# A change to a kernel

A Trainium2 kernel in Tile for eight cores. Each change is traced through the code before it is run; then its result is given, and at the end why.

## The inputs

From the reference program:

~~~python
D_MODEL = 2048
BATCH = 1
SEQ = 256
DEPTH = 2
N_A = DEPTH // 2
N_B = DEPTH - N_A
N_META = 16
CONV_WIDTH = 3
HEAD_DIM = 128
N_HEADS = D_MODEL // HEAD_DIM
D_FF = ((8 * D_MODEL // 3 + 255) // 256) * 256
BLOCK = 128
PAD = BLOCK - N_META
EPS = 1e-6
NEG = -1e30
kernel_name = "yoco_shortconv_forgetting_attn_meta"
_drawn_inputs = setup_float32
def setup_float32(seed: int = 0) -> dict:
    key = jax.random.key(0)
    ks = jax.random.split(key, 24)
    D, F, H, Dh = D_MODEL, D_FF, N_HEADS, HEAD_DIM
    nrm = lambda k, shape, s: jax.random.normal(k, shape, jnp.float32) * s
    gain = lambda k, shape: 1.0 + nrm(k, shape, 0.02)
    out_s = 0.5 / math.sqrt(DEPTH)
    return {
        "x": nrm(ks[0], (BATCH, SEQ, D), 1.0),
        "meta": nrm(ks[1], (N_META, D), 1.0),
        "a_norm": gain(ks[2], (N_A, D)),
        "a_w_in": nrm(ks[3], (N_A, D, 3 * D), D ** -0.5),
        "a_conv": nrm(ks[4], (N_A, CONV_WIDTH, D), CONV_WIDTH ** -0.5),
        "a_w_out": nrm(ks[5], (N_A, D, D), D ** -0.5 * out_s),
        "kv_norm": gain(ks[6], (D,)),
        "w_kv": nrm(ks[7], (D, 2 * H * Dh), D ** -0.5),
        "k_norm": gain(ks[8], (Dh,)),
        "w_f": nrm(ks[9], (D, H), D ** -0.5),
        "b_f": 3.0 + nrm(ks[10], (H,), 0.5),
        "b_norm": gain(ks[11], (N_B, D)),
        "b_w_q": nrm(ks[12], (N_B, D, H * Dh), D ** -0.5),
        "b_q_norm": gain(ks[13], (N_B, Dh)),
        "b_w_o": nrm(ks[14], (N_B, H * Dh, D), D ** -0.5 * out_s),
        "ffn_norm": gain(ks[15], (DEPTH, D)),
        "ffn_w_gu": nrm(ks[16], (DEPTH, D, 2 * F), D ** -0.5),
        "ffn_w_down": nrm(ks[17], (DEPTH, F, D), F ** -0.5 * out_s),
    }
def setup_float32(seed=0):
    import zlib
    import numpy as np
    out = dict(_drawn_inputs(seed))
    spreads = {}
    factors = {'a_norm': 4.59,
     'kv_norm': 47.873,
     'k_norm': 53.11,
     'w_f': 3.758,
     'b_norm': 59.705,
     'b_q_norm': 56.218,
     'ffn_norm': 26.143,
     'b_f': 28.552}
    for name, (base, spread) in spreads.items():
        noise = np.random.default_rng([zlib.crc32(name.encode()), seed]).standard_normal(out[name].shape)
        drawn = base * np.exp(spread * noise) if base else spread * noise
        out[name] = __import__('jax').numpy.asarray(drawn.astype(out[name].dtype))
    for name, factor in factors.items():
        out[name] = (out[name] * factor).astype(out[name].dtype)
    return out
def setup_inputs():
    return {k: jnp.asarray(v).astype(jnp.bfloat16) for k, v in setup_float32(0).items()}
~~~

## The kernel

This version passes the check below.

~~~python
import contextlib
import math
import concourse.bass as bass
from concourse import mybir
BF, F16, F32 = mybir.dt.bfloat16, mybir.dt.float16, mybir.dt.float32
ACT = mybir.ActivationFunctionType
ALU = mybir.AluOpType
AX = mybir.AxisListType
SYNC = mybir.DependencyInfo(mybir.DependencyClass.Sync, mybir.DependencyReason.DATA)
NOSYNC = mybir.DependencyInfo(mybir.DependencyClass.NoSync, mybir.DependencyReason.DATA)
ORDER = (3, 4, 0, 1, 2)
GROUPS = [list(range(8))]
MESH = ("core_a", "core_b", "hbm")
D, L, S, FF = 2048, 272, 256, 5632
FC = FF // 8
EPS = 1e-6
NEG = -1e30
HS = 8
GS = 5
AS = 6
RS2 = 4
def input_shard_spec():
    return {
        "a_conv": (None, None, MESH),
        "a_w_out": (None, None, MESH),
        "w_f": (None, MESH),
        "b_f": (MESH,),
        "b_w_q": (None, None, MESH),
        "b_w_o": (None, None, MESH),
        "ffn_norm": (None, MESH),
        "ffn_w_down": (None, None, MESH),
    }
def kernel(tc, ins, outs):
    nc = tc.nc
    out = outs[0]
    V, A, P, T, SP = nc.vector, nc.scalar, nc.gpsimd, nc.tensor, nc.sync
    with contextlib.ExitStack() as es:
        es.enter_context(tc.manual_schedule(engines={mybir.EngineType.PE, mybir.EngineType.SP, mybir.EngineType.DVE, mybir.EngineType.Activation}))
        const = es.enter_context(tc.sbuf_pool(name="const", bufs=1))
        wp = es.enter_context(tc.sbuf_pool(name="wp", bufs=1))
        agp = es.enter_context(tc.sbuf_pool(name="agp", bufs=1))
        res = es.enter_context(tc.sbuf_pool(name="res", bufs=1))
        tmp = es.enter_context(tc.sbuf_pool(name="tmp", bufs=2))
        ps = es.enter_context(tc.psum_pool(name="ps", bufs=1))
        def mm_ps(name):
            return ps.tile([128, 512], F32, name=name, tag="mm", bufs=6)
        def aux_ps(name, dt=F32, n=512):
            return ps.tile([128, n], dt, name=name, tag="aux", bufs=2)
        last_silu = []
        def lnexp_tables():
            i = A.preload_act_table_set("natural_log_exp_and_others")
            if last_silu:
                tc.add_manual_dep(i.ins, last_silu[-1].ins.name, NOSYNC, reason="table order")
            return i
        xt = [wp.tile([128, D], BF, name=f"xt{t}", tag=f"wd{t}") for t in range(2)]
        mt = wp.tile([16, D], BF, name="mt", tag="wd2")
        rows0 = const.tile([16, 128], BF, name="rows0")
        A.dma_start(out=rows0[:], in_=ins["a_norm"][0].rearrange("(k p) -> k p", p=128))
        A.dma_start(out=mt[:], in_=ins["meta"][:, :])
        tab = lnexp_tables()
        def load_x(q):
            for t in range(2):
                SP.dma_start(out=xt[t][:, 512 * q : 512 * q + 512], in_=ins["x"][0, 128 * t : 128 * t + 128, 512 * q : 512 * q + 512])
        load_x(0)
        pid = nc.sync.partition_id()
        load_x(1)
        issued, gate = [], []
        def hold(op):
            gate.append(op)
        def load(t, src, pieces=1):
            n = t.shape[1]
            for i in range(pieces):
                lo, hi = n * i // pieces, n * (i + 1) // pieces
                d = SP.dma_start(out=t[:, lo:hi], in_=src[:, lo:hi])
                if len(issued) >= 4:
                    tc.add_manual_dep(d.ins, issued[-4].ins.name, SYNC, reason="loads in flight")
                while gate:
                    tc.add_manual_dep(d.ins, gate.pop().ins.name, SYNC, reason="exchange first")
                issued.append(d)
        def w256(name):
            return wp.tile([128, 8, 256], BF, name=name, tag="w256", bufs=10)
        def load256(src, name, off=None, flat=False):
            v = src.rearrange("(a r p) c -> p a r c" if flat else "(r a p) c -> p a r c", r=8, a=2)
            r = []
            for a in range(2):
                t = w256(f"{name}{a}")
                load(t[:], v[:, a] if off is None else v[:, a, :, bass.ds(off, 256)], 2)
                r.append(t)
            return r
        COLS = ((384, 256), (0, 384))
        gus, downs = [{}, {}], [{}, {}]
        def load_gum(l):
            v = ins["ffn_w_gu"][l].rearrange("(r a p) c -> p a r c", r=8, a=2)
            for a in range(2):
                t = gus[l]["m", a] = wp.tile([128, 8, 128], BF, name=f"gum{l}{a}", tag=f"gum{a}")
                for x in range(2):
                    load(t[:, :, 64 * x : 64 * x + 64], v[:, a, :, bass.ds(pid * FC + (x * FF + 640), 64)])
        def load_gu(l, gi, a, parts=(0, 1)):
            v = ins["ffn_w_gu"][l].rearrange("(r a p) c -> p a r c", r=8, a=2)
            c0, cw = COLS[gi]
            if 0 in parts:
                gus[l][gi, a] = wp.tile([128, 8, 2, cw], BF, name=f"gu{l}{gi}{a}", tag=f"gu{gi}{a}")
            t = gus[l][gi, a]
            for x in parts:
                load(t[:, :, x, :], v[:, a, :, bass.ds(pid * FC + (x * FF + c0), cw)], 2 + gi)
        def load_downm(l):
            m = downs[l]["m"] = wp.tile([128, 4, 256], BF, name=f"wdm{l}", tag="wdm")
            vm = ins["ffn_w_down"][l].rearrange("(j b q) c -> b q j c", b=2, q=FC)
            for b in range(2):
                load(m[b * 64 : b * 64 + 64], vm[b, 640:704])
        def load_down(l, k):
            v = ins["ffn_w_down"][l].rearrange("(r q) c -> q r c", q=FC)
            t = downs[l][k] = wp.tile([128, 8, 256], BF, name=f"wd{l}{k}", tag=f"wd{k}")
            load(t[:], v[128 * ORDER[k] : 128 * ORDER[k] + 128], 2)
        wide = const.tile([128, 512], BF, name="wide")
        V.memset(wide[:], 1.0)
        def keep_warm(n):
            p = mm_ps("warm")
            for _ in range(n):
                T.matmul(p[:], wide[:, 0:128], wide[:], start=True, stop=True)
        keep_warm(7)
        idf = const.tile([128, 128], F32, name="idf")
        V.memset(idf[:], 1.0)
        P.affine_select(idf[:], idf[:], [[-1, 128]], ALU.is_equal, 0.0, base=0, channel_multiplier=1)
        idb = const.tile([128, 128], BF, name="idb")
        V.tensor_copy(idb[:], idf[:])
        ones = const.tile([128, 128], BF, name="ones")
        V.memset(ones[:], 1.0)
        ones32 = const.tile([128, 128], F32, name="ones32")
        V.memset(ones32[:], 1.0)
        zrow = const.tile([2, L], F32, name="zrow")
        P.memset(zrow[:], 0.0)
        def cvec(val, name):
            t = const.tile([128, 1], F32, name=name)
            V.memset(t[:], val)
            return t
        eps_c = cvec(EPS, "eps_c")
        rs2_c = cvec(RS2 * math.log(2.0), "rs2_c")
        hs_c = cvec(HS * math.log(2.0), "hs_c")
        hn_c = cvec(EPS * EPS * 4.0**-RS2, "hn_c")
        hn8 = const.tile([8, 128], BF, name="hn8")
        V.memset(hn8[:], 128.0 / D * 4.0**-RS2)
        qs_c = cvec(-0.5 * math.log(128.0), "qs_c")
        u_pad = [res.tile([128, 2 + L], F32, name=f"u{a}") for a in range(2)]
        for a in range(2):
            V.memset(u_pad[a][:, 0:2], 0.0)
        def ag_tile(name, n=L, dt=F16):
            return agp.tile([128, 8, n], dt, name=name, tag="ag", bufs=6)
        def stat_tiles(name, n):
            return (
                agp.tile([8, 2, n], BF, name=f"{name}_all", tag="st", bufs=2),
                agp.tile([1, 2, n], BF, name=f"{name}_row", tag="str", bufs=2),
            )
        def stat_row(sqs, row, n, warm):
            p = aux_ps("stat_ps")
            for a in range(2):
                if warm:
                    keep_warm(4)
                T.matmul(p[0:1, :n], ones[:, 0:1], sqs[a], start=a == 0, stop=a == 1)
            A.copy(row[:, 0, :], p[0:1, :n])
            V.tensor_sub(row[:, 1, :], p[0:1, :n], row[:, 0, :])
            if warm:
                keep_warm(3)
        def send(cc, k, dst, src):
            inc = cc.remote_dma_broadcast_einops(dst, src, remote_sem=cc.sems[k], repeat="R p f -> S p R f")
            cc.wait_inc(cc.sems[k], inc, acquire=[dst])
        def send_rows(cc, k, dst, src):
            inc = cc.remote_dma_broadcast_einops(dst, src, remote_sem=cc.sems[k], repeat="R p t f -> S (R p) t f")
            cc.wait_inc(cc.sems[k], inc, acquire=[dst])
        def rsqrt(dst, src, n, mean, bias=None, dep=None):
            t = tmp.tile([128, L], F32, name="lnt", tag="fc")
            i = A.activation(t[:, :n], src, ACT.Ln, bias=eps_c[:], scale=1.0 / mean)
            if dep is not None:
                tc.add_manual_dep(i.ins, dep.ins.name, NOSYNC, reason="table order")
            A.activation(dst, t[:, :n], ACT.Exp, bias=0.0 if bias is None else bias[:], scale=-0.5)
        def rs_tile(st, n, name, bias=None, dep=None):
            p = aux_ps("rs_ps")
            for t in range(2):
                T.matmul(p[:, :n], ones[0:8, :], st[:, t, :], start=t == 0, stop=t == 1)
            r = tmp.tile([128, L], F32, name=name, tag="rs")
            rsqrt(r[:, :n], p[:, :n], n, D, bias, dep)
            return r
        def half_mm(p, w, col, rhs, a, n, off=0, first=None, last=None):
            first = a == 0 if first is None else first
            last = a == 1 if last is None else last
            for r in range(8):
                T.matmul(p[:, :n], w[a][:, r, col : col + 128], rhs[a][:, r, off : off + n], start=first and r == 0, stop=last and r == 7)
        w_in = ins["a_w_in"][0]
        wc = [w256("wc0"), w256("wc1")]
        for q in range(4):
            v = w_in[512 * q : 512 * q + 512, bass.ds(pid * 256 + D, 256)].rearrange("(r p) c -> p r c", p=128)
            load(wc[q // 2][:, 4 * (q % 2) : 4 * (q % 2) + 4], v)
            if q == 0:
                load_x(2)
                load_x(3)
        rows = const.tile([44, 128], BF, name="rows")
        SP.dma_start(out=rows[0:6, :], in_=ins["a_conv"][0].rearrange("j (a p) -> (j a) p", p=128))
        SP.dma_start(out=rows[6:10, :], in_=ins["ffn_norm"].rearrange("l (a p) -> (l a) p", p=128))
        SP.dma_start(out=rows[10:26, :], in_=ins["kv_norm"].rearrange("(k p) -> k p", p=128))
        SP.dma_start(out=rows[26:42, :], in_=ins["b_norm"][0].rearrange("(k p) -> k p", p=128))
        SP.dma_start(out=rows[42:43, :], in_=ins["k_norm"][:].unsqueeze(0))
        SP.dma_start(out=rows[43:44, :], in_=ins["b_q_norm"][0].unsqueeze(0))
        wh = load256(w_in, "wh", pid * 256 + 2 * D, True)
        xs = const.tile([128, 2, 256], BF, name="xs")
        hs = const.tile([16, 256], BF, name="hs")
        SP.dma_start(out=xs[:], in_=ins["x"][0, :, bass.ds(pid * 256, 256)].rearrange("(t p) c -> p t c", p=128))
        SP.dma_start(out=hs[:], in_=ins["meta"][:, bass.ds(pid * 256, 256)])
        wb = load256(w_in, "wb", pid * 256, True)
        wo1 = load256(ins["a_w_out"][0], "wo1")
        load_gum(0)
        a_ps = aux_ps("a_ps", BF, 1024)
        T.transpose(a_ps[:, 0:16], rows0[:], idb[0:16, 0:16])
        an = const.tile([128, 16], F32, name="an")
        V.tensor_copy(an[:], a_ps[:, 0:16])
        xa = [ag_tile(f"xa{i}") for i in range(2)]
        pc = [mm_ps("pc0"), mm_ps("pc1")]
        ss = const.tile([128, 3, 2], F32, name="ss")
        junk = wp.tile([128, 2, 1024], BF, name="junk", tag="wd3")
        def in_mm(p, w, m, k):
            i, r = k // 8, k % 8
            T.matmul(p[:, :L], w[i][:, r, 128 * m : 128 * m + 128], xa[i][:, r, :], start=k == 0, stop=k == 15)
        m_ps = aux_ps("m_ps", BF, 1024)
        for k in range(16):
            T.transpose(m_ps[:, 16 * k : 16 * k + 16], mt[:, 128 * k : 128 * k + 128], idb[0:16, 0:16])
        for i in range(2):
            V.tensor_mul(
                xa[i][:, :, 0:16],
                m_ps[:, 128 * i : 128 * i + 128].rearrange("p (k t) -> p k t", t=16),
                an[:, 8 * i : 8 * i + 8].unsqueeze(2).to_broadcast([128, 8, 16]),
            )
        for r in range(10):
            if r < 8:
                xT = ps.tile([128, 2, 512], BF, name="xT", tag="mm", bufs=6)
                for a in range(2):
                    c = slice(128 * (2 * r + a), 128 * (2 * r + a) + 128)
                    for t in range(2):
                        T.transpose(xT[:, a, 128 * t : 128 * t + 128], xt[t][:, c], idb[:])
                k = 2 * r
                V.tensor_scalar_mul(xa[k // 8][:, k % 8, 16:], xT[:, 0, :S], an[:, k : k + 1])
                A.mul(xa[k // 8][:, k % 8 + 1, 16:], xT[:, 1, :S], an[:, k + 1 : k + 2])
                if r in (1, 5):
                    i = r // 4
                    A.activation(junk[0:16, 0], mt[:, 1024 * i : 1024 * i + 1024], ACT.Square, accum_out=ss[0:16, 2, i : i + 1])
                if r in (3, 6):
                    i = r // 4
                    c = slice(1024 * i, 1024 * i + 1024)
                    A.activation(junk[:, 0], xt[0][:, c], ACT.Square, accum_out=ss[:, 0, i : i + 1])
                    V.scalar_tensor_tensor(junk[:, 1], xt[1][:, c], 1.0, xt[1][:, c], ALU.mult, ALU.mult, accum_out=ss[:, 1, i : i + 1])
            if r >= 2:
                for k in (2 * r - 4, 2 * r - 3):
                    for m in range(2):
                        in_mm(pc[m], wc, m, k)
        ga = [ag_tile(f"ga{a}") for a in range(2)]
        hog = [None, None]
        with tc.collective(replica_groups=GROUPS, shared_outs=[ga[0][:], ga[1][:]], sems=2) as cc:
            ph = [mm_ps("ph0"), mm_ps("ph1")]
            for k in range(16):
                in_mm(ph[0], wh, 0, k)
            V.tensor_add(ss[:, 0:2, 0], ss[:, 0:2, 0], ss[:, 0:2, 1])
            V.tensor_add(ss[0:16, 2, 0:1], ss[0:16, 2, 0:1], ss[0:16, 2, 1:2])
            rs_ps = aux_ps("rs_ps")
            for t in range(2):
                d = tmp.tile([128, 128], F32, name="d", tag="fa")
                V.tensor_scalar_mul(d[:], idf[:], ss[:, t, 0:1])
                T.matmul(rs_ps[:, 16 + 128 * t : 144 + 128 * t], ones32[:], d[:], start=True, stop=True)
            d = tmp.tile([16, 16], F32, name="dm", tag="z0", bufs=1)
            V.tensor_scalar_mul(d[:], idf[0:16, 0:16], ss[0:16, 2, 0:1])
            T.matmul(rs_ps[:, 0:16], ones32[0:16, :], d[:], start=True, stop=True)
            lnt = tmp.tile([128, L], F32, name="lnt", tag="fc")
            A.activation(lnt[:], rs_ps[:, :L], ACT.Ln, bias=eps_c[:], scale=1.0 / D)
            rsq = tmp.tile([128, L], F32, name="rsq", tag="fb")
            A.activation(rsq[:], lnt[:], ACT.Exp, scale=-1.0)
            rs = tmp.tile([128, L], F32, name="rs0", tag="rs")
            A.activation(rs[:], lnt[:], ACT.Exp, scale=-0.5)
            vecs_ps = aux_ps("vecs_ps", BF, 1024)
            T.transpose(vecs_ps[:, 0:44], rows[:], idb[0:44, 0:44])
            vec = const.tile([128, 44], F32, name="vec")
            V.tensor_copy(vec[:], vecs_ps[:, 0:44])
            convw = const.tile([128, 6], F32, name="convw")
            V.tensor_scalar_mul(convw[:], vec[:, 0:6], 2.0**-GS)
            ffng = const.tile([128, 4], F32, name="ffng")
            V.tensor_scalar_mul(ffng[:], vec[:, 6:10], 2.0**-HS)
            ffns = const.tile([128, 4], F32, name="ffns")
            V.tensor_scalar_mul(ffns[:], vec[:, 6:10], 2.0 ** (GS - HS))
            for k in range(16):
                in_mm(ph[1], wh, 1, k)
            cvs = [tmp.tile([128, L], F32, name=f"cv{m}", tag="fc") for m in range(2)]
            crs = [tmp.tile([128, L], F32, name=f"c{m}", tag="fa") for m in range(2)]
            for m in range(2):
                V.tensor_mul(crs[m][:], pc[m][:, :L], rsq[:])
            for m in range(2):
                V.tensor_mul(u_pad[m][:, 2:], ph[m][:, :L], crs[m][:])
                A.mul(cvs[m][:], u_pad[m][:, 0:L], convw[:, m : m + 1])
            for j in (1, 2):
                for m in range(2):
                    V.scalar_tensor_tensor(
                        cvs[m][:], u_pad[m][:, j : j + L], convw[:, 2 * j + m : 2 * j + m + 1], cvs[m][:], ALU.mult, ALU.add
                    )
            for m in range(2):
                V.tensor_mul(cvs[m][:], cvs[m][:], rs[:, :L])
            for m in range(2):
                p = mm_ps("pb")
                for k in range(16):
                    in_mm(p, wb, m, k)
                g = tmp.tile([128, L], F16, name="g", tag="hg")
                g_op = V.tensor_mul(g[:], p[:, :L], cvs[m][:])
                send(cc, m, ga[m][:], g[:])
            idh = const.tile([128, 128], F16, name="idh")
            A.copy(idh[:], idf[:])
            tri = const.tile([128, 128], BF, name="tri")
            P.memset(tri[:], 0.0)
            P.affine_select(tri[:], tri[:], [[-1, 128]], ALU.is_ge, NEG, base=0, channel_multiplier=1)
            sel = const.tile([66, 2, 128], BF, name="sel")
            P.memset(sel[:], 0.0)
            for i in range(3):
                P.affine_select(sel[:], sel[:], [[-1, 2], [0, 128]], ALU.not_equal, -1.0, base=-32 * i, channel_multiplier=1)
            cum3 = const.tile([66, L], BF, name="cum3")
            P.memset(cum3[:], 0.0)
            h = res.tile([128, 2, L], F32, name="h")
            hT = ps.tile([128, 2, 512], BF, name="hT", tag="mm", bufs=6)
            for a in range(2):
                T.transpose(hT[:, a, 0:16], hs[:, 128 * a : 128 * a + 128], idb[0:16, 0:16])
                for t in range(2):
                    T.transpose(hT[:, a, 16 + 128 * t : 144 + 128 * t], xs[:, t, 128 * a : 128 * a + 128], idb[:])
                A.copy(h[:, a], hT[:, a, :L])
            for m in range(2):
                hog[m] = tmp.tile([128, L], F32, name="hog", tag="hog")
                V.tensor_scalar_mul(hog[m][:], h[:, m], ffng[:, m : m + 1])
            keep_warm(7)
        hold(g_op)
        load_gu(0, 0, 0)
        load_gu(0, 0, 1, (0,))
        def out_half(cc, a, p, n, off, scale, gscale, dst, wait=False):
            g = tmp.tile([128, L], F16, name="hg", tag="hg")
            op = V.scalar_tensor_tensor(g[:, :n], p[:, :n], gscale, hog[a][:, off:], ALU.mult, ALU.add)
            send(cc, a, dst[:], g[:, :n])
            if a == 1 and wait:
                hold(op)
            V.scalar_tensor_tensor(h[:, a, off:], p[:, :n], scale, h[:, a, off:], ALU.mult, ALU.add)
            sq = tmp.tile([128, L], BF, name="sq", tag="sq")
            A.activation(sq[:, :n], h[:, a, off:], ACT.Square)
            return sq[:, :n]
        def gu_lhs(gu, i, x, a, r):
            if i == 5:
                return gu["m", a][:, r, :]
            gi, c = (0, 128 * (i - 3)) if i >= 3 else (1, 128 * i)
            return gu[gi, a][:, r, x, c : c + 128]
        def gu_half(p, gu, i, x, src, a, n):
            for r in range(8):
                T.matmul(p[:, :n], gu_lhs(gu, i, x, a, r), src[a][:, r, :n], start=a == 0 and r == 0, stop=a == 1 and r == 7)
        def silu_gate(pg, rs, n, lo, hi):
            gp = tmp.tile([128, L], F32, name="gp", tag="fa")
            e = tmp.tile([128, L], F32, name="e", tag="fb")
            V.tensor_mul(gp[lo:hi, :n], pg[lo:hi, :n], rs[lo:hi, :n])
            last_silu.append(A.activation(e[lo:hi, :n], gp[lo:hi, :n], ACT.Silu))
            return e
        def ffn_first(gu, src, n):
            r = []
            for name, i, x in (("pm", 5, 0), ("pg", 3, 0), ("pu", 3, 1)):
                p = mm_ps(name)
                gu_half(p, gu, i, x, src, 0, n)
                r.append(p)
            return r
        def ffn_up(l, gu, src, n, st, begun, extra, dep):
            pm, pg, pu = begun
            gu_half(pm, gu, 5, 0, src, 1, n)
            rs = rs_tile(st, n, "rsf", hs_c, dep)
            mixed = agp.tile([128, 9, L], F16, name=f"mx{l}", tag="mx")
            acts = [agp.tile([128, 8, L], F16, name=f"act{l}{i}", tag=f"act{i}") for i in ORDER]
            dst = [mixed[0:64, 1:9, :n], mixed[64:128, 0:8, :n]] + [t[:, :, :n] for t in acts]
            with tc.collective(replica_groups=GROUPS, shared_outs=dst, sems=7) as cc:
                e = silu_gate(pm, rs, n, 0, 64)
                gs = tmp.tile([128, L], F32, name="gs", tag="fc")
                V.scalar_tensor_tensor(gs[64:128, :n], e[0:64, :n], 2.0**-AS, rs[0:64, :n], ALU.mult, ALU.mult)
                am = tmp.tile([128, L], F16, name="am", tag="am")
                V.tensor_mul(am[64:128, :n], pm[64:128, :n], gs[64:128, :n])
                for b in range(2):
                    send(cc, b, dst[b], am[64:128, :n])
                for k, i in enumerate(ORDER):
                    if k:
                        pg, pu = mm_ps("pg"), mm_ps("pu")
                        gu_half(pg, gu, i, 0, src, 0, n)
                    gu_half(pg, gu, i, 0, src, 1, n)
                    e = silu_gate(pg, rs, n, 0, 128)
                    V.scalar_tensor_tensor(e[:, :n], e[:, :n], 2.0**-AS, rs[:, :n], ALU.mult, ALU.mult)
                    if k:
                        gu_half(pu, gu, i, 1, src, 0, n)
                    gu_half(pu, gu, i, 1, src, 1, n)
                    at = tmp.tile([128, L], F16, name="at", tag="at")
                    V.tensor_mul(at[:, :n], pu[:, :n], e[:, :n])
                    send(cc, 2 + k, dst[2 + k], at[:, :n])
                    extra(k)
            return mixed, acts
        def fold(t, raw, a, col, eng):
            for k in range(8):
                g = vec[:, col + 2 * k + a : col + 2 * k + a + 1]
                if eng is A:
                    A.mul(t[:, k], raw[a][:, k], g)
                else:
                    eng.tensor_scalar_mul(t[:, k], raw[a][:, k], g)
        def folded(name):
            return [wp.tile([128, 8, 256], F16, name=f"{name}{a}", tag="w256", bufs=10) for a in range(2)]
        h1a = [ag_tile(f"h1a{a}") for a in range(2)]
        st1, row1 = stat_tiles("s1", L)
        with tc.collective(replica_groups=GROUPS, shared_outs=[h1a[0][:], h1a[1][:], st1[:]], sems=3) as cc:
            p = [mm_ps("po0"), mm_ps("po1")]
            for a in range(2):
                for m in range(2):
                    half_mm(p[m], wo1, 128 * m, ga, a, L)
            sqs = [out_half(cc, m, p[m], L, 0, 2.0**GS, ffns[:, m : m + 1], h1a[m], True) for m in range(2)]
            stat_row(sqs, row1, L, True)
            send_rows(cc, 2, st1[:], row1[:])
        load_gu(0, 0, 1, (1,))
        load_gu(0, 1, 0)
        load_gu(0, 1, 1)
        load_downm(0)
        for k in range(5):
            load_down(0, k)
        wk_raw = load256(ins["w_kv"], "wkr", pid * 256)
        wq_raw = load256(ins["b_w_q"][0], "wqr")
        wf_raw = const.tile([128, 16, 2], BF, name="wf_raw")
        A.dma_start(out=wf_raw[:], in_=ins["w_f"].rearrange("(k p) h -> p k h", p=128))
        bf2 = const.tile([2, 1], BF, name="bf2")
        A.dma_start(out=bf2[:], in_=ins["b_f"][:].unsqueeze(1))
        begun = ffn_first(gus[0], h1a, L)
        mixed, acts = ffn_up(0, gus[0], h1a, L, st1, begun, lambda k: None, tab)
        for m in range(2):
            hog[m] = tmp.tile([128, L], F32, name="hog", tag="hog")
            V.tensor_scalar_mul(hog[m][:], h[:, m], 2.0**-RS2)
        bff = const.tile([2, 1], F32, name="bff")
        V.tensor_copy(bff[:], bf2[:])
        wff = const.tile([128, 16, 2], F16, name="wff")
        for j in range(2):
            V.tensor_mul(wff[:, :, j], wf_raw[:, :, j], vec[:, 10:26])
        def gate_half(a):
            for r in range(8):
                T.matmul(pf[0:2, :L], wff[:, 2 * r + a, :], h2a[a][:, r, :], start=a == 0 and r == 0, stop=a == 1 and r == 7)
        h2a = [ag_tile(f"h2a{a}") for a in range(2)]
        st2, row2 = stat_tiles("s2", L)
        with tc.collective(replica_groups=GROUPS, shared_outs=[h2a[0][:], h2a[1][:], st2[:]], sems=3) as cc:
            tab = lnexp_tables()
            sqs = []
            for m in range(2):
                p = mm_ps("pd")
                for j in range(4):
                    T.matmul(p[:, :L], downs[0]["m"][:, j, 128 * m : 128 * m + 128], mixed[:, 2 * j + 1, :L], start=j == 0, stop=False)
                for k in range(5):
                    for r in range(8):
                        T.matmul(p[:, :L], downs[0][k][:, r, 128 * m : 128 * m + 128], acts[k][:, r, :L], start=False, stop=k == 4 and r == 7)
                sqs.append(out_half(cc, m, p, L, 0, 2.0**AS, 2.0 ** (AS - RS2), h2a[m]))
                if m == 0:
                    wk, wq = folded("wk"), folded("wq")
                    fold(wk[0], wk_raw, 0, 10, V)
                    fold(wk[1], wk_raw, 1, 10, V)
                    fold(wq[0], wq_raw, 0, 26, A)
            pf, pk0, pq0 = (mm_ps(n) for n in ("pf", "pk0", "pq0"))
            gate_half(0)
            stat_row(sqs, row2, L, False)
            send_rows(cc, 2, st2[:], row2[:])
            fold(wq[1], wq_raw, 1, 26, V)
            half_mm(pk0, wk, 0, h2a, 0, L)
            half_mm(pq0, wq, 0, h2a, 0, S, off=16)
        wv_raw = load256(ins["w_kv"], "wvr", pid * 256 + D)
        wv = folded("wv")
        for a in range(2):
            fold(wv[a], wv_raw, a, 10, V)
        load_gum(1)
        load_gu(1, 0, 0)
        load_gu(1, 0, 1)
        wo2 = load256(ins["b_w_o"][0], "wo2")
        load_gu(1, 1, 0)
        def head_sq(p, n):
            sq = tmp.tile([128, L], BF, name="sqh", tag="sqh")
            A.activation(sq[:, :n], p[:, :n], ACT.Square, scale=EPS**-0.5)
            return sq
        def head_norm(sq, n, off, bias):
            pn = aux_ps("pn")
            for t in range(2):
                T.matmul(pn[:, :n], hn8[:], st2[:, t, off:], start=t == 0, stop=False)
            T.matmul(pn[:, :n], ones[:], sq[:, :n], start=False, stop=True)
            t = tmp.tile([128, L], F32, name="lnt", tag="fc")
            A.activation(t[:, :n], pn[:, :n], ACT.Ln, bias=hn_c[:], scale=EPS / 128)
            r = tmp.tile([128, L], F32, name="rn", tag="fb")
            A.activation(r[:, :n], t[:, :n], ACT.Exp, bias=0.0 if bias is None else bias[:], scale=-0.5)
            return r
        def normed(p, r, n, gcol, name):
            t = res.tile([128, n], F16, name=name)
            V.scalar_tensor_tensor(t[:], p[:, :n], vec[:, gcol : gcol + 1], r[:, :n], ALU.mult, ALU.mult)
            return t
        def scores(j):
            r = []
            for b in range(2):
                n = 144 + 128 * b
                p = mm_ps("psc")
                T.matmul(p[:, :n], sel[:, j, :], cum3[:, :n], start=True, stop=False)
                T.matmul(p[:, n - 128 : n], idb[:], tri[:], start=False, stop=False)
                T.matmul(p[:, :n], qn[j][:, 128 * b : 128 * b + 128], kn[j][:, :n], start=False, stop=True)
                r.append(p)
            return r
        def exps(j, psc):
            r = []
            for b in range(2):
                n = 144 + 128 * b
                mx = tmp.tile([128, 1], F32, name="mxx", tag="mxx")
                V.reduce_max(mx[:], psc[b][:, :n], axis=AX.X, negate=True)
                t = res.tile([128, n], F16, name=f"pr{j}{b}")
                sm = tmp.tile([128, 1], F32, name="sm", tag="sm")
                A.activation(t[:], psc[b][:, :n], ACT.Exp, bias=mx[:], accum_out=sm[:])
                r.append((t, sm))
            return r
        def normalized(r):
            for t, sm in r:
                V.reciprocal(sm[:], sm[:])
                V.tensor_scalar_mul(t[:], t[:], sm[:])
        def p_transposed(j, r):
            pt = aux_ps("pt", F16, 1024)
            (p0, _), (p1, _) = r
            T.transpose(pt[:, 0:128], p0[:, 0:128], idh[:])
            T.transpose(pt[0:16, 384:512], p0[:, 128:144], idh[:])
            T.transpose(pt[:, 128:256], p1[:, 0:128], idh[:])
            T.transpose(pt[:, 256:384], p1[:, 128:256], idh[:])
            T.transpose(pt[0:16, 512:640], p1[:, 256:272], idh[:])
            t = res.tile([128, 640], F16, name=f"pT{j}")
            V.tensor_copy(t[:, 0:384], pt[:, 0:384])
            A.copy(t[0:16, 384:640], pt[0:16, 384:640])
            return t
        def v_scaled(pv):
            vT = tmp.tile([128, L], F16, name="vT", tag="vT")
            V.tensor_mul(vT[:], pv[:, :L], rs[:])
            return vT
        def v_tokens(vT):
            pvt = aux_ps("pvt", F16, 1024)
            for k in range(3):
                w = min(128, L - 128 * k)
                T.transpose(pvt[0:w, 128 * k : 128 * k + 128], vT[:, 128 * k : 128 * k + w], idh[:])
            vt = tmp.tile([128, 384], F16, name="vt", tag="vt")
            V.tensor_copy(vt[:, 0:256], pvt[:, 0:256])
            A.copy(vt[0:16, 256:384], pvt[0:16, 256:384])
            return vt
        def attend(cc, j, vt, pT):
            po = mm_ps("pot")
            T.matmul(po[:, :256], vt[:, 0:128], pT[:, 0:256], start=True, stop=False)
            T.matmul(po[:, 0:128], vt[0:16, 128:256], pT[0:16, 384:512], start=False, stop=False)
            T.matmul(po[:, 128:256], vt[:, 128:256], pT[:, 256:384], start=False, stop=False)
            T.matmul(po[:, 128:256], vt[0:16, 256:384], pT[0:16, 512:640], start=False, stop=True)
            o = tmp.tile([128, S], F16, name="o", tag="o")
            op = V.tensor_copy(o[:], po[:, :S])
            send(cc, j, oa[j][:], o[:])
            return op
        oa = [ag_tile(f"oa{j}", S) for j in range(2)]
        with tc.collective(replica_groups=GROUPS, shared_outs=[oa[0][:], oa[1][:]], sems=2) as cc:
            gate_half(1)
            half_mm(pk0, wk, 0, h2a, 1, L)
            half_mm(pq0, wq, 0, h2a, 1, S, off=16)
            k0 = head_sq(pk0, L)
            rs = rs_tile(st2, L, "rsa", rs2_c, tab)
            q0 = head_sq(pq0, S)
            kn, qn = [None, None], [None, None]
            pk1 = mm_ps("pk1")
            half_mm(pk1, wk, 128, h2a, 0, L)
            rk0 = head_norm(k0, L, 0, None)
            z = tmp.tile([2, L], F32, name="z", tag="z0", bufs=1)
            V.tensor_mul(z[:], pf[0:2, :L], rs[0:2, :])
            V.tensor_scalar_add(z[:], z[:], bff[:])
            fe = tmp.tile([2, L], F32, name="fe", tag="z1", bufs=1)
            A.activation(fe[:], z[:], ACT.Abs)
            A.activation(fe[:], fe[:], ACT.Exp, scale=-1.0)
            A.activation(fe[:], fe[:], ACT.Ln, bias=1.0)
            kn[0] = normed(pk0, rk0, L, 42, "kn0")
            V.scalar_tensor_tensor(z[:], z[:], 0.0, fe[:], ALU.min, ALU.subtract)
            cum = res.tile([2, L], F32, name="cum")
            V.tensor_tensor_scan(cum[:], z[:], zrow[:], 0.0, ALU.add, ALU.add)
            half_mm(pk1, wk, 128, h2a, 1, L)
            rq0 = head_norm(q0, S, 16, qs_c)
            k1 = head_sq(pk1, L)
            pq1 = mm_ps("pq1")
            half_mm(pq1, wq, 128, h2a, 0, S, off=16)
            half_mm(pq1, wq, 128, h2a, 1, S, off=16)
            A.copy(cum3[0:2], cum[:])
            qn[0] = normed(pq0, rq0, S, 43, "qn0")
            V.tensor_sub(fe[:], cum[:], cum3[0:2])
            mid = tmp.tile([2, L], BF, name="mid", tag="mid", bufs=1)
            V.tensor_copy(mid[:], fe[:])
            V.tensor_sub(cum3[64:66], fe[:], mid[:])
            V.tensor_copy(cum3[32:34], mid[:])
            q1 = head_sq(pq1, S)
            rk1 = head_norm(k1, L, 0, None)
            kn[1] = normed(pk1, rk1, L, 42, "kn1")
            pv0 = mm_ps("pv0")
            half_mm(pv0, wv, 0, h2a, 0, L)
            psc0 = scores(0)
            r0 = exps(0, psc0)
            rq1 = head_norm(q1, S, 16, qs_c)
            half_mm(pv0, wv, 0, h2a, 1, L)
            normalized(r0)
            qn[1] = normed(pq1, rq1, S, 43, "qn1")
            vT0 = v_scaled(pv0)
            pv1 = mm_ps("pv1")
            half_mm(pv1, wv, 128, h2a, 0, L)
            psc1 = scores(1)
            pT0 = p_transposed(0, r0)
            r1 = exps(1, psc1)
            half_mm(pv1, wv, 128, h2a, 1, L)
            vt0 = v_tokens(vT0)
            keep_warm(2)
            vT1 = v_scaled(pv1)
            normalized(r1)
            vt1 = v_tokens(vT1)
            keep_warm(1)
            attend(cc, 0, vt0, pT0)
            keep_warm(1)
            pT1 = p_transposed(1, r1)
            keep_warm(2)
            hold(attend(cc, 1, vt1, pT1))
            keep_warm(5)
            load_gu(1, 1, 1)
            for m in range(2):
                hog[m] = tmp.tile([128, L], F32, name="hog", tag="hog")
                V.tensor_scalar_mul(hog[m][:], h[:, m], ffng[:, 2 + m : 3 + m])
        h3a = [ag_tile(f"h3a{a}", S) for a in range(2)]
        st3, row3 = stat_tiles("s3", S)
        with tc.collective(replica_groups=GROUPS, shared_outs=[h3a[0][:], h3a[1][:], st3[:]], sems=3) as cc:
            p = [mm_ps("pr0"), mm_ps("pr1")]
            for a in range(2):
                for m in range(2):
                    half_mm(p[m], wo2, 128 * m, oa, a, S)
                if a == 0:
                    keep_warm(5)
            sqs = [out_half(cc, m, p[m], S, 16, 1.0, ffng[:, 2 + m : 3 + m], h3a[m], True) for m in range(2)]
            stat_row(sqs, row3, S, True)
            send_rows(cc, 2, st3[:], row3[:])
        load_downm(1)
        for k in range(5):
            load_down(1, k)
        h3t = res.tile([128, 2, 256], F32, name="h3t")
        def extra1(k):
            if k == 1:
                for t in range(2):
                    pt = aux_ps("pht")
                    for a in range(2):
                        T.transpose(pt[:, 128 * a : 128 * a + 128], h[:, a, 16 + 128 * t : 144 + 128 * t], idf[:])
                    V.tensor_copy(h3t[:, t], pt[:, :256])
        begun = ffn_first(gus[1], h3a, S)
        mixed, acts = ffn_up(1, gus[1], h3a, S, st3, begun, extra1, None)
        pieces = ((0, 0, 256), (1, 0, 128), (1, 128, 128))
        ot = [ag_tile(f"ot{i}", w, BF) for i, (_, _, w) in enumerate(pieces)]
        with tc.collective(replica_groups=GROUPS, shared_outs=[o[:] for o in ot], sems=3) as cc:
            for i, (t, c, w) in enumerate(pieces):
                p = mm_ps("pe")
                q = slice(128 * t, 128 * t + 128)
                for j in range(4):
                    T.matmul(p[:, :w], mixed[:, 2 * j + 1, q], downs[1]["m"][:, j, c : c + w], start=j == 0, stop=False)
                for k in range(5):
                    for r in range(8):
                        T.matmul(p[:, :w], acts[k][:, r, q], downs[1][k][:, r, c : c + w], start=False, stop=k == 4 and r == 7)
                y = tmp.tile([128, 256], BF, name="y", tag="y")
                V.scalar_tensor_tensor(y[:, :w], p[:, :w], 2.0**AS, h3t[:, t, c : c + w], ALU.mult, ALU.add)
                send(cc, i, ot[i][:], y[:, :w])
                dst = out[0, 128 * t : 128 * t + 128, :].rearrange("p (r c) -> p r c", r=8)
                SP.dma_start(out=dst[:, :, c : c + w], in_=ot[i][:])
~~~

## The check

Each version is built for the chip and then run in the instruction-level simulator with its race detector on. The run must end, and the outputs must be finite and agree with the reference within bounds. A version can fail by a data race, a semaphore race, a deadlock, NaN or inf, wrong values, a read of memory that it has not written, or a refusal by the build. The simulator fills memory that was never written with NaN and refuses most reads of bytes that still belong to an earlier tile. Tile gives a tile its slot at its first write; tiles of one tag take their slots in the order in which the code first writes them, while other ready work may be reordered; a deadlock over slots is found when the kernel is built.

## Change 1, to the kernel above

~~~diff
--- before.py
+++ after.py
@@ -151,16 +151,12 @@
                 agp.tile([8, 2, n], BF, name=f"{name}_all", tag="st", bufs=2),
                 agp.tile([1, 2, n], BF, name=f"{name}_row", tag="str", bufs=2),
             )
-        def stat_row(sqs, row, n, warm):
+        def stat_row(sqs, row, n):
             p = aux_ps("stat_ps")
             for a in range(2):
-                if warm:
-                    keep_warm(4)
-                T.matmul(p[0:1, :n], ones[:, 0:1], sqs[a], start=a == 0, stop=a == 1)
+                T.matmul(p[0:1, :n], ones[:, 0:1], sqs[a][:, :n], start=a == 0, stop=a == 1)
             A.copy(row[:, 0, :], p[0:1, :n])
             V.tensor_sub(row[:, 1, :], p[0:1, :n], row[:, 0, :])
-            if warm:
-                keep_warm(3)
         def send(cc, k, dst, src):
             inc = cc.remote_dma_broadcast_einops(dst, src, remote_sem=cc.sems[k], repeat="R p f -> S p R f")
             cc.wait_inc(cc.sems[k], inc, acquire=[dst])
@@ -180,11 +176,11 @@
             r = tmp.tile([128, L], F32, name=name, tag="rs")
             rsqrt(r[:, :n], p[:, :n], n, D, bias, dep)
             return r
-        def half_mm(p, w, col, rhs, a, n, off=0, first=None, last=None):
-            first = a == 0 if first is None else first
-            last = a == 1 if last is None else last
+        def halves(n):
+            return ((0, n // 2), (n // 2, n))
+        def half_mm(p, w, col, rhs, a, n, off=0):
             for r in range(8):
-                T.matmul(p[:, :n], w[a][:, r, col : col + 128], rhs[a][:, r, off : off + n], start=first and r == 0, stop=last and r == 7)
+                T.matmul(p[:, :n], w[a][:, r, col : col + 128], rhs[a][:, r, off : off + n], start=a == 0 and r == 0, stop=a == 1 and r == 7)
         w_in = ins["a_w_in"][0]
         wc = [w256("wc0"), w256("wc1")]
         for q in range(4):
@@ -216,9 +212,9 @@
         pc = [mm_ps("pc0"), mm_ps("pc1")]
         ss = const.tile([128, 3, 2], F32, name="ss")
         junk = wp.tile([128, 2, 1024], BF, name="junk", tag="wd3")
-        def in_mm(p, w, m, k):
+        def in_mm(p, w, m, k, lo=0, hi=L):
             i, r = k // 8, k % 8
-            T.matmul(p[:, :L], w[i][:, r, 128 * m : 128 * m + 128], xa[i][:, r, :], start=k == 0, stop=k == 15)
+            T.matmul(p[:, : hi - lo], w[i][:, r, 128 * m : 128 * m + 128], xa[i][:, r, lo:hi], start=k == 0, stop=k == 15)
         m_ps = aux_ps("m_ps", BF, 1024)
         for k in range(16):
             T.transpose(m_ps[:, 16 * k : 16 * k + 16], mt[:, 128 * k : 128 * k + 128], idb[0:16, 0:16])
@@ -252,7 +248,7 @@
                         in_mm(pc[m], wc, m, k)
         ga = [ag_tile(f"ga{a}") for a in range(2)]
         hog = [None, None]
-        with tc.collective(replica_groups=GROUPS, shared_outs=[ga[0][:], ga[1][:]], sems=2) as cc:
+        with tc.collective(replica_groups=GROUPS, shared_outs=[ga[0][:], ga[1][:]], sems=4) as cc:
             ph = [mm_ps("ph0"), mm_ps("ph1")]
             for k in range(16):
                 in_mm(ph[0], wh, 0, k)
@@ -298,13 +294,14 @@
                     )
             for m in range(2):
                 V.tensor_mul(cvs[m][:], cvs[m][:], rs[:, :L])
-            for m in range(2):
-                p = mm_ps("pb")
-                for k in range(16):
-                    in_mm(p, wb, m, k)
-                g = tmp.tile([128, L], F16, name="g", tag="hg")
-                g_op = V.tensor_mul(g[:], p[:, :L], cvs[m][:])
-                send(cc, m, ga[m][:], g[:])
+            gt = [tmp.tile([128, L], F16, name="g", tag="hg") for _ in range(2)]
+            for t, (lo, hi) in enumerate(halves(L)):
+                for m in range(2):
+                    p = mm_ps("pb")
+                    for k in range(16):
+                        in_mm(p, wb, m, k, lo, hi)
+                    g_op = V.tensor_mul(gt[m][:, lo:hi], p[:, : hi - lo], cvs[m][:, lo:hi])
+                    send(cc, 2 * t + m, ga[m][:, :, lo:hi], gt[m][:, lo:hi])
             idh = const.tile([128, 128], F16, name="idh")
             A.copy(idh[:], idf[:])
             tri = const.tile([128, 128], BF, name="tri")
@@ -326,44 +323,43 @@
             for m in range(2):
                 hog[m] = tmp.tile([128, L], F32, name="hog", tag="hog")
                 V.tensor_scalar_mul(hog[m][:], h[:, m], ffng[:, m : m + 1])
-            keep_warm(7)
         hold(g_op)
         load_gu(0, 0, 0)
         load_gu(0, 0, 1, (0,))
-        def out_half(cc, a, p, n, off, scale, gscale, dst, wait=False):
-            g = tmp.tile([128, L], F16, name="hg", tag="hg")
-            op = V.scalar_tensor_tensor(g[:, :n], p[:, :n], gscale, hog[a][:, off:], ALU.mult, ALU.add)
-            send(cc, a, dst[:], g[:, :n])
-            if a == 1 and wait:
-                hold(op)
-            V.scalar_tensor_tensor(h[:, a, off:], p[:, :n], scale, h[:, a, off:], ALU.mult, ALU.add)
-            sq = tmp.tile([128, L], BF, name="sq", tag="sq")
-            A.activation(sq[:, :n], h[:, a, off:], ACT.Square)
-            return sq[:, :n]
+        def residual_add(cc, k, a, p, lo, hi, off, scale, gscale, dst, g, sq):
+            op = V.scalar_tensor_tensor(g[:, lo:hi], p[:, : hi - lo], gscale, hog[a][:, off + lo : off + hi], ALU.mult, ALU.add)
+            send(cc, k, dst[:, :, lo:hi], g[:, lo:hi])
+            hv = h[:, a, off + lo : off + hi]
+            V.scalar_tensor_tensor(hv, p[:, : hi - lo], scale, hv, ALU.mult, ALU.add)
+            A.activation(sq[:, lo:hi], hv, ACT.Square)
+            return op
+        def out_tiles():
+            g = [tmp.tile([128, L], F16, name="hg", tag="hg") for _ in range(2)]
+            return g, [tmp.tile([128, L], BF, name="sq", tag="sq") for _ in range(2)]
         def gu_lhs(gu, i, x, a, r):
             if i == 5:
                 return gu["m", a][:, r, :]
             gi, c = (0, 128 * (i - 3)) if i >= 3 else (1, 128 * i)
             return gu[gi, a][:, r, x, c : c + 128]
-        def gu_half(p, gu, i, x, src, a, n):
+        def gu_half(p, gu, i, x, src, a, lo, hi):
             for r in range(8):
-                T.matmul(p[:, :n], gu_lhs(gu, i, x, a, r), src[a][:, r, :n], start=a == 0 and r == 0, stop=a == 1 and r == 7)
+                T.matmul(p[:, lo:hi], gu_lhs(gu, i, x, a, r), src[a][:, r, lo:hi], start=a == 0 and r == 0, stop=a == 1 and r == 7)
         def silu_gate(pg, rs, n, lo, hi):
             gp = tmp.tile([128, L], F32, name="gp", tag="fa")
             e = tmp.tile([128, L], F32, name="e", tag="fb")
             V.tensor_mul(gp[lo:hi, :n], pg[lo:hi, :n], rs[lo:hi, :n])
             last_silu.append(A.activation(e[lo:hi, :n], gp[lo:hi, :n], ACT.Silu))
             return e
-        def ffn_first(gu, src, n):
-            r = []
-            for name, i, x in (("pm", 5, 0), ("pg", 3, 0), ("pu", 3, 1)):
-                p = mm_ps(name)
-                gu_half(p, gu, i, x, src, 0, n)
-                r.append(p)
-            return r
+        def ffn_first(gu, src, n, between):
+            r = [(mm_ps(name), i, x) for name, i, x in (("pm", 5, 0), ("pg", 3, 0), ("pu", 3, 1))]
+            for lo, hi in halves(n):
+                for a in range(2):
+                    for p, i, x in r:
+                        gu_half(p, gu, i, x, src, a, lo, hi)
+                    between()
+            return [p for p, _, _ in r]
         def ffn_up(l, gu, src, n, st, begun, extra, dep):
             pm, pg, pu = begun
-            gu_half(pm, gu, 5, 0, src, 1, n)
             rs = rs_tile(st, n, "rsf", hs_c, dep)
             mixed = agp.tile([128, 9, L], F16, name=f"mx{l}", tag="mx")
             acts = [agp.tile([128, 8, L], F16, name=f"act{l}{i}", tag=f"act{i}") for i in ORDER]
@@ -379,13 +375,13 @@
                 for k, i in enumerate(ORDER):
                     if k:
                         pg, pu = mm_ps("pg"), mm_ps("pu")
-                        gu_half(pg, gu, i, 0, src, 0, n)
-                    gu_half(pg, gu, i, 0, src, 1, n)
+                        for a in range(2):
+                            gu_half(pg, gu, i, 0, src, a, 0, n)
                     e = silu_gate(pg, rs, n, 0, 128)
                     V.scalar_tensor_tensor(e[:, :n], e[:, :n], 2.0**-AS, rs[:, :n], ALU.mult, ALU.mult)
                     if k:
-                        gu_half(pu, gu, i, 1, src, 0, n)
-                    gu_half(pu, gu, i, 1, src, 1, n)
+                        for a in range(2):
+                            gu_half(pu, gu, i, 1, src, a, 0, n)
                     at = tmp.tile([128, L], F16, name="at", tag="at")
                     V.tensor_mul(at[:, :n], pu[:, :n], e[:, :n])
                     send(cc, 2 + k, dst[2 + k], at[:, :n])
@@ -402,27 +398,35 @@
             return [wp.tile([128, 8, 256], F16, name=f"{name}{a}", tag="w256", bufs=10) for a in range(2)]
         h1a = [ag_tile(f"h1a{a}") for a in range(2)]
         st1, row1 = stat_tiles("s1", L)
-        with tc.collective(replica_groups=GROUPS, shared_outs=[h1a[0][:], h1a[1][:], st1[:]], sems=3) as cc:
-            p = [mm_ps("po0"), mm_ps("po1")]
-            for a in range(2):
+        with tc.collective(replica_groups=GROUPS, shared_outs=[h1a[0][:], h1a[1][:], st1[:]], sems=5) as cc:
+            g, sqs = out_tiles()
+            for t, (lo, hi) in enumerate(halves(L)):
+                p = [mm_ps("po0"), mm_ps("po1")]
+                for a in range(2):
+                    for m in range(2):
+                        half_mm(p[m], wo1, 128 * m, ga, a, hi - lo, lo)
                 for m in range(2):
-                    half_mm(p[m], wo1, 128 * m, ga, a, L)
-            sqs = [out_half(cc, m, p[m], L, 0, 2.0**GS, ffns[:, m : m + 1], h1a[m], True) for m in range(2)]
-            stat_row(sqs, row1, L, True)
-            send_rows(cc, 2, st1[:], row1[:])
-        load_gu(0, 0, 1, (1,))
-        load_gu(0, 1, 0)
-        load_gu(0, 1, 1)
-        load_downm(0)
-        for k in range(5):
-            load_down(0, k)
-        wk_raw = load256(ins["w_kv"], "wkr", pid * 256)
-        wq_raw = load256(ins["b_w_q"][0], "wqr")
-        wf_raw = const.tile([128, 16, 2], BF, name="wf_raw")
-        A.dma_start(out=wf_raw[:], in_=ins["w_f"].rearrange("(k p) h -> p k h", p=128))
-        bf2 = const.tile([2, 1], BF, name="bf2")
-        A.dma_start(out=bf2[:], in_=ins["b_f"][:].unsqueeze(1))
-        begun = ffn_first(gus[0], h1a, L)
+                    op = residual_add(cc, 2 * t + m, m, p[m], lo, hi, 0, 2.0**GS, ffns[:, m : m + 1], h1a[m], g[m], sqs[m])
+            hold(op)
+            load_gu(0, 0, 1, (1,))
+            load_gu(0, 1, 0)
+            load_gu(0, 1, 1)
+            load_downm(0)
+            for k in range(5):
+                load_down(0, k)
+            wk_raw = load256(ins["w_kv"], "wkr", pid * 256)
+            wq_raw = load256(ins["b_w_q"][0], "wqr")
+            wf_raw = const.tile([128, 16, 2], BF, name="wf_raw")
+            A.dma_start(out=wf_raw[:], in_=ins["w_f"].rearrange("(k p) h -> p k h", p=128))
+            bf2 = const.tile([2, 1], BF, name="bf2")
+            A.dma_start(out=bf2[:], in_=ins["b_f"][:].unsqueeze(1))
+            calls = []
+            def after_first():
+                if not calls:
+                    stat_row(sqs, row1, L)
+                    send_rows(cc, 4, st1[:], row1[:])
+                calls.append(1)
+            begun = ffn_first(gus[0], h1a, L, after_first)
         mixed, acts = ffn_up(0, gus[0], h1a, L, st1, begun, lambda k: None, tab)
         for m in range(2):
             hog[m] = tmp.tile([128, L], F32, name="hog", tag="hog")
@@ -439,7 +443,7 @@
         st2, row2 = stat_tiles("s2", L)
         with tc.collective(replica_groups=GROUPS, shared_outs=[h2a[0][:], h2a[1][:], st2[:]], sems=3) as cc:
             tab = lnexp_tables()
-            sqs = []
+            g, sqs = out_tiles()
             for m in range(2):
                 p = mm_ps("pd")
                 for j in range(4):
@@ -447,7 +451,7 @@
                 for k in range(5):
                     for r in range(8):
                         T.matmul(p[:, :L], downs[0][k][:, r, 128 * m : 128 * m + 128], acts[k][:, r, :L], start=False, stop=k == 4 and r == 7)
-                sqs.append(out_half(cc, m, p, L, 0, 2.0**AS, 2.0 ** (AS - RS2), h2a[m]))
+                residual_add(cc, m, m, p, 0, L, 0, 2.0**AS, 2.0 ** (AS - RS2), h2a[m], g[m], sqs[m])
                 if m == 0:
                     wk, wq = folded("wk"), folded("wq")
                     fold(wk[0], wk_raw, 0, 10, V)
@@ -455,7 +459,7 @@
                     fold(wq[0], wq_raw, 0, 26, A)
             pf, pk0, pq0 = (mm_ps(n) for n in ("pf", "pk0", "pq0"))
             gate_half(0)
-            stat_row(sqs, row2, L, False)
+            stat_row(sqs, row2, L)
             send_rows(cc, 2, st2[:], row2[:])
             fold(wq[1], wq_raw, 1, 26, V)
             half_mm(pk0, wk, 0, h2a, 0, L)
@@ -619,16 +623,26 @@
                 V.tensor_scalar_mul(hog[m][:], h[:, m], ffng[:, 2 + m : 3 + m])
         h3a = [ag_tile(f"h3a{a}", S) for a in range(2)]
         st3, row3 = stat_tiles("s3", S)
-        with tc.collective(replica_groups=GROUPS, shared_outs=[h3a[0][:], h3a[1][:], st3[:]], sems=3) as cc:
-            p = [mm_ps("pr0"), mm_ps("pr1")]
-            for a in range(2):
+        with tc.collective(replica_groups=GROUPS, shared_outs=[h3a[0][:], h3a[1][:], st3[:]], sems=5) as cc:
+            g, sqs = out_tiles()
+            p = [[mm_ps(f"pr{t}{m}") for m in range(2)] for t in range(2)]
+            for t, (lo, hi) in enumerate(halves(S)):
                 for m in range(2):
-                    half_mm(p[m], wo2, 128 * m, oa, a, S)
-                if a == 0:
-                    keep_warm(5)
-            sqs = [out_half(cc, m, p[m], S, 16, 1.0, ffng[:, 2 + m : 3 + m], h3a[m], True) for m in range(2)]
-            stat_row(sqs, row3, S, True)
-            send_rows(cc, 2, st3[:], row3[:])
+                    half_mm(p[t][m], wo2, 128 * m, oa, 0, hi - lo, lo)
+            keep_warm(5)
+            for t, (lo, hi) in enumerate(halves(S)):
+                for m in range(2):
+                    half_mm(p[t][m], wo2, 128 * m, oa, 1, hi - lo, lo)
+                    op = residual_add(cc, 2 * t + m, m, p[t][m], lo, hi, 16, 1.0, ffng[:, 2 + m : 3 + m], h3a[m], g[m], sqs[m])
+            hold(op)
+            keep_warm(2)
+            calls = []
+            def after_first():
+                if not calls:
+                    stat_row(sqs, row3, S)
+                    send_rows(cc, 4, st3[:], row3[:])
+                calls.append(1)
+            begun = ffn_first(gus[1], h3a, S, after_first)
         load_downm(1)
         for k in range(5):
             load_down(1, k)
@@ -640,7 +654,6 @@
                     for a in range(2):
                         T.transpose(pt[:, 128 * a : 128 * a + 128], h[:, a, 16 + 128 * t : 144 + 128 * t], idf[:])
                     V.tensor_copy(h3t[:, t], pt[:, :256])
-        begun = ffn_first(gus[1], h3a, S)
         mixed, acts = ffn_up(1, gus[1], h3a, S, st3, begun, extra1, None)
         pieces = ((0, 0, 256), (1, 0, 128), (1, 128, 128))
         ot = [ag_tile(f"ot{i}", w, BF) for i, (_, _, w) in enumerate(pieces)]
~~~

### Trace

1. Hunks in order.
 - `stat_row`: loses `warm` and its `keep_warm` calls; slices `sqs[a][:, :n]`.
 - `halves(n)` added; `half_mm` loses `first`/`last`.
 - `in_mm`: gains `lo, hi`; output `p[:, : hi - lo]`.
 - First exchange: `sems=4`; two `gt` tiles (tag "hg"); four `pb` tiles (tag "mm"); sends on column halves of `ga`; `keep_warm(7)` removed.
 - `out_half` becomes `residual_add` plus `out_tiles` (tags "hg", "sq").
 - `gu_half`: column range; `ffn_first` does both contraction halves for each column half, calling `between`; `ffn_up` drops the a=1 remainder for `pm`, `pg`, `pu`.
 - h1 exchange: `sems=5`, four `po` tiles; loads and `ffn_first` move inside.
 - h2 exchange: full-width `residual_add`.
 - h3 exchange: `sems=5`, four `pr` tiles, `ffn_first` inside; the old call is deleted.

2. `stat_row`. All three calls now pass three arguments: `(sqs, row1, L)`, `(sqs, row2, L)`, `(sqs, row3, S)`. `out_tiles` returns full tiles of 272 columns, so the slice gives 272 or 256, matching `p[0:1, :n]`. For S, the squares fill 0:128 and 128:256 and nothing reads 256:272. The removed `keep_warm` tiles had no reader and carried no wait for another instruction.

3. `in_mm` halves. `halves(272)` is (0,136), (136,272). Trip t=0, m=0: 16 matmuls into `pb[:, :136]` from `xa[i][:, r, 0:136]`, start at k=0, stop at k=15. Trip t=1, m=1: a fourth `pb` receives columns 136:272 at offset 0, and `V.tensor_mul(gt[m][:, lo:hi], p[:, : hi - lo], cvs[m][:, lo:hi])` pairs them correctly. Calls for `pc` and `ph` keep the defaults 0 and L.

4. Could the four `pb` tiles starve the six "mm" slots? Before them `pc0`, `pc1`, `ph0`, `ph1` hold four. VectorE frees the first two with `crs` and the others with `u_pad`, all written before the `gt` multiplies. Those need `rsq` and `rs`, whose matmuls into `rs_ps` come before `pb` on TensorE. At worst the third `pb` waits for `pc0`, and nothing needed for that release sits behind it. No cycle.

5. `gt` on "hg" has two slots. First writes are `gt[0]`, then `gt[1]`, both at t=0; t=1 writes the other columns. Does the t=1 write hit bytes the first send reads? The send reads 0:136, the write takes 136:272: disjoint. The later `g` of `out_tiles` are first written in the h1 exchange and wait for these sends.

6. Semaphores: `2 * t + m` gives 0, 1, 2, 3, and each index gets one send and one `wait_inc`. In h1 and h3, 0 to 3 plus 4 for the rows fits `sems=5`. h2 uses 0, 1, 2 of 3. Can one half's increments satisfy the other's wait? No, each half has its own semaphore, as the Trainium skill's DMA page asks for transfers in flight together.

7. Destination of a send: `ga[m][:, :, lo:hi]` is [128, 8, 136], source [128, 136]. The two halves are disjoint in every rank's row, and together cover the tile in `shared_outs`. The sliced form itself is used by `t[:, :, :n]` in `ffn_up` at n=256 on 272-wide tiles. `acquire=[dst]` covers exactly the half that arrived. A reader of 0:136 follows acquire 0 or 1, and of 136:272 follows acquire 2 or 3, since all four sends are written before any reader.

8. h1 products. t=0: `half_mm(p[m], wo1, 128 * m, ga, a, 136, 0)` for a=0, 1 fills `po0`, `po1` with start at a=0, r=0 and stop at a=1, r=7. t=1 uses offset 136 and fresh tiles. `residual_add` reads `hog[a][:, lo:hi]`, writes `g[m]`, updates the same columns of `h`, and squares them into `sq`. The send precedes the update of `h`, and its source is `g`, not `h`. Values equal the old full-width ones.

9. Is reading `h1a` inside its own collective premature? Each `send` has a `wait_inc` with an acquire ahead of the reader; the final block likewise reads `ot[i]` by DMA within its collective after `send`. The row send, semaphore 4, is issued after the first twenty-four matmuls. Those need only half 0 of `h1a[0]` from all cores, and no core's half sends depend on its row send. No cross-core cycle.

10. `ffn_first` accumulation. The three banks `pm`, `pg`, `pu` each hold two column groups. For 0:136, a=0 starts and a=1 stops; only then does 136:272 start. The second start clears written bits for the whole bank. Does that damage 0:136? The Trainium skill's PSUM page states `first_mm` clears bits and not data, and an open group would lose its partial sum. Here the first group is finished, so its data stays and nothing adds to it again. Had the loops over `a` and halves been exchanged, sums would be lost; the printed nest puts `for a` inside `for lo, hi`.

11. `ffn_up` then reads finished sums. At k=0 no matmul remains for `pg`, `pu`; at k=1 to 4 both a=0 and a=1 run on 0:n. No group is missed or doubled. `rs_tile(st, ...)` follows the row send in both callers.

12. Moved loads. `load_gu(0, 0, 1, (1,))` still precedes `ffn_first`, which reads `gu[0, 1]` with x=1. `hold(op)` gates on the last `residual_add`, whose inputs need `ga`, `wo1` and `hog`, loaded or computed earlier. The "w256" count: wc 2, wh 2, wb 2, wo1 2, wkr 2 fill ten; wqr takes the slots of `wc0`, `wc1`, finished with long before. `wd0` to `wd3` held `xt`, `mt`, `junk`, also finished. So the synchronous loads, now written before the row send, do not wait on it. `wf_raw` and `bf2` sit in `const` and block ScalarE on no slot.

13. h3. Four `pr` tiles of 128 columns are opened with a=0, then `keep_warm(5)` takes a fifth slot, then a=1 closes each in turn. Each group has its own bank, so open groups do not clear one another. `keep_warm(2)` takes the sixth; `pm`, `pg`, `pu` follow released `warm` and `pr` tiles, whose VectorE readers depend on earlier TensorE work. `off + lo : off + hi` gives 16:144 and 144:272, inside 272. `oa` offsets end at 256.

14. h2. `residual_add(cc, m, m, p, 0, L, 0, ...)` reproduces the old full-width operation. Both `g` and `sq` are first written in order m=0, 1, after the h1 users of those slots: h1 `sq` is last read in `stat_row`, h1 `g` by its sends.

15. Legality: VectorE operands each take at most one PSUM input; matmul widths are 128 to 272 in one bank; starts such as column 136 in fp32 are aligned. Closure names `sqs`, `row1`, `cc`, `g`, `op` are bound before use, and `calls` makes the row send run once in four `between` calls.

16. Weighing. No fault follows from the printed lines. The riskiest access is the second start in the shared bank of `ffn_first`, closed by the loop nest that finishes each column half first. Next is reading `h1a` by halves within the collective, closed by `cc.wait_inc(cc.sems[k], inc, acquire=[dst])`. How the builder treats a partial acquire of a shared output is not printed, and leaves the remaining doubt. The forecast is a pass.

Verdict before the run: it passes the check (chance of passing: 82 in 100).

### Result

The version passed the check.

## Why change 1 passed

A near version read memory that it had not written, or went out of bounds:

~~~text
concourse.bass_interp.WorkerFailure: Worker process crashed during simulation: 1 (exit code 1), 2 (exit code 1), 3 (exit code 1), 4 (exit code 1), 5 (exit code 1), 6 (exit code 1), 7 (exit code 1), 8 (exit code 1)
Worker 1 raised RuntimeError: Attempt to read data for sbuf tensor gu001_536 (id: 68) accessed memory that's uninitialized
(The other workers' errors are in this exception's `raised`, and on stderr.)
~~~

From that version to this one:

~~~diff
--- before.py
+++ after.py
@@ -409,4 +409,16 @@
                     op = residual_add(cc, 2 * t + m, m, p[m], lo, hi, 0, 2.0**GS, ffns[:, m : m + 1], h1a[m], g[m], sqs[m])
             hold(op)
+            load_gu(0, 0, 1, (1,))
+            load_gu(0, 1, 0)
+            load_gu(0, 1, 1)
+            load_downm(0)
+            for k in range(5):
+                load_down(0, k)
+            wk_raw = load256(ins["w_kv"], "wkr", pid * 256)
+            wq_raw = load256(ins["b_w_q"][0], "wqr")
+            wf_raw = const.tile([128, 16, 2], BF, name="wf_raw")
+            A.dma_start(out=wf_raw[:], in_=ins["w_f"].rearrange("(k p) h -> p k h", p=128))
+            bf2 = const.tile([2, 1], BF, name="bf2")
+            A.dma_start(out=bf2[:], in_=ins["b_f"][:].unsqueeze(1))
             calls = []
             def after_first():
@@ -416,16 +428,4 @@
                 calls.append(1)
             begun = ffn_first(gus[0], h1a, L, after_first)
-        load_gu(0, 0, 1, (1,))
-        load_gu(0, 1, 0)
-        load_gu(0, 1, 1)
-        load_downm(0)
-        for k in range(5):
-            load_down(0, k)
-        wk_raw = load256(ins["w_kv"], "wkr", pid * 256)
-        wq_raw = load256(ins["b_w_q"][0], "wqr")
-        wf_raw = const.tile([128, 16, 2], BF, name="wf_raw")
-        A.dma_start(out=wf_raw[:], in_=ins["w_f"].rearrange("(k p) h -> p k h", p=128))
-        bf2 = const.tile([2, 1], BF, name="bf2")
-        A.dma_start(out=bf2[:], in_=ins["b_f"][:].unsqueeze(1))
         mixed, acts = ffn_up(0, gus[0], h1a, L, st1, begun, lambda k: None, tab)
         for m in range(2):
~~~

The change moves `ffn_first` into the h1 collective. Its `gu_half` calls read `gu_lhs(gu, 3, 1, a, r)`, which is `gu[0, a][:, r, 1, 0:128]`. Before that point only `load_gu(0, 0, 1, (0,))` had filled `gu001`, so its x=1 half was still unwritten.

This version writes `load_gu(0, 0, 1, (1,))` after `hold(op)` and before `begun = ffn_first(gus[0], h1a, L, after_first)`. Tile records the matmul as a reader of that DMA, and TensorE waits for it.

In the near version the load block came after the `with` block, so after `ffn_first`. The message names `gu001_536` as uninitialized: `gu{l}{gi}{a}` with l=0, gi=0, a=1, the one `gu` tile whose two halves are loaded by separate `load_gu` calls. The tile had its x=0 half, so the unwritten bytes were in the x=1 half, met first at the pu product with a=1. The message does not print the column.

The deciding rule is from the code and the message: in straight code like this, a dependency that Tile itself records for a read can only point to a write that the program traces before the read. In the first kernel the same load stood before its `ffn_first` call.

The column halves are safe too: each send's `wait_inc` acquires the slice read, and `for a` runs inside `for lo, hi`.

The trace in hindsight. The forecast was right. Step 12 decided it: `load_gu(0, 0, 1, (1,))` "still precedes `ffn_first`", with the x=1 read named.

The slot accounts of step 12 hold on a recount: wc 2, wh 2, wb 2, wo1 2 and wkr 2 fill the ten, wqr reuses the slots of `wc0`, `wc1`, and `wd0` to `wd3` held `xt`, `mt`, `junk`. Step 15's "matmul widths are 128 to 272" is not exact: the `keep_warm` matmuls write 512 columns, which is still one bank. 

Step 9's reading inside the collective is settled by the declared wait of `wait_inc`: it holds no engine, and accesses to the acquired slice wait. The doubt in step 16 about a partial acquire is settled for the simulator by this pass; on the chip it is not run.

To carry over. When a consumer is moved earlier in a Tile kernel, check that every part of a tile loaded in pieces, here the x=1 half of `gu[0, 1]`, is still written in the program before the consumer reads it.
